# A change to a kernel

A Trainium2 kernel in raw Bass. Each change is traced through the code before it is run; then its result is given, and at the end why.

## The inputs

From the reference program:

~~~python
D_MODEL = 1024
BATCH = 1
SEQ = 128
DEPTH = 2
DEC_BATCH = 1
DEC_SEQ = 512
PAST_LEN = 128
GRID_W = 64
Q_BLOCK = 128
EPS = 1e-6
ROPE_THETA = 10000.0
N_MLA = (DEPTH + 1) // 2
N_GQA = DEPTH // 2
MLA_HEADS = 16
MLA_NOPE = 64
MLA_ROPE = 32
MLA_V = 64
Q_LORA = 384
KV_LORA = 256
KV_DIM = KV_LORA + MLA_ROPE
MLA_SCALE = 1.0 / math.sqrt(MLA_NOPE + MLA_ROPE)
GQA_HEADS = 16
GQA_KV_HEADS = 4
GQA_GROUP = GQA_HEADS // GQA_KV_HEADS
GQA_HEAD_DIM = 64
GQA_SCALE = 1.0 / math.sqrt(GQA_HEAD_DIM)
N_GROUPS = 4
EXPERTS_PER_GROUP = 4
N_EXPERTS = N_GROUPS * EXPERTS_PER_GROUP
TOP_K = 2
EXPERT_FF = 256
kernel_name = "hybrid_mla_gqa_hmoe_diffusion_step"
_drawn_inputs = setup_inputs
def setup_inputs(seed: int = 0) -> dict:
    key = jax.random.key(seed)
    ks = iter(jax.random.split(key, 40))
    f32 = jnp.float32
    D = D_MODEL
    def nrm(shape, scale):
        return scale * jax.random.normal(next(ks), shape, f32)
    def gain(shape):
        return 1.0 + 0.05 * jax.random.normal(next(ks), shape, f32)
    return {
        "x_prompt": nrm((BATCH, SEQ, D), 1.0),
        "x_sample": nrm((DEC_BATCH, DEC_SEQ, D), 1.0),
        "cache_mla": nrm((DEC_BATCH, N_MLA, PAST_LEN, KV_DIM), 1.0),
        "cache_gqa": nrm((DEC_BATCH, N_GQA, PAST_LEN, 2, GQA_KV_HEADS, GQA_HEAD_DIM), 1.0),
        "c": nrm((DEC_BATCH, D), 1.0),
        "c_ctx": nrm((D,), 1.0),
        "ada_w": nrm((DEPTH, D, 6 * D), 0.5 * D ** -0.5),
        "ada_b": nrm((DEPTH, 6 * D), 0.01),
        "norm_mix": gain((DEPTH, D)),
        "norm_ffn": gain((DEPTH, D)),
        "mla_w_dq": nrm((N_MLA, D, Q_LORA), D ** -0.5),
        "mla_q_norm": gain((N_MLA, Q_LORA)),
        "mla_w_uq": nrm((N_MLA, Q_LORA, MLA_HEADS * (MLA_NOPE + MLA_ROPE)), Q_LORA ** -0.5),
        "mla_w_dkv": nrm((N_MLA, D, KV_DIM), D ** -0.5),
        "mla_kv_norm": gain((N_MLA, KV_LORA)),
        "mla_w_uk": nrm((N_MLA, KV_LORA, MLA_HEADS, MLA_NOPE), KV_LORA ** -0.5),
        "mla_w_uv": nrm((N_MLA, KV_LORA, MLA_HEADS, MLA_V), KV_LORA ** -0.5),
        "mla_w_o": nrm((N_MLA, MLA_HEADS * MLA_V, D), (MLA_HEADS * MLA_V) ** -0.5),
        "gqa_w_qkv": nrm((N_GQA, D, (GQA_HEADS + 2 * GQA_KV_HEADS) * GQA_HEAD_DIM), D ** -0.5),
        "gqa_q_norm": gain((N_GQA, GQA_HEAD_DIM)),
        "gqa_k_norm": gain((N_GQA, GQA_HEAD_DIM)),
        "gqa_w_o": nrm((N_GQA, GQA_HEADS * GQA_HEAD_DIM, D), (GQA_HEADS * GQA_HEAD_DIM) ** -0.5),
        "moe_w_group": nrm((DEPTH, D, N_GROUPS), D ** -0.5),
        "moe_b_group": nrm((DEPTH, N_GROUPS), 0.01),
        "moe_w_expert": nrm((DEPTH, D, N_EXPERTS), D ** -0.5),
        "moe_b_expert": nrm((DEPTH, N_EXPERTS), 0.01),
        "moe_w_gate": nrm((DEPTH, N_EXPERTS, D, EXPERT_FF), D ** -0.5),
        "moe_w_up": nrm((DEPTH, N_EXPERTS, D, EXPERT_FF), D ** -0.5),
        "moe_w_down": nrm((DEPTH, N_EXPERTS, EXPERT_FF, D), EXPERT_FF ** -0.5),
        "final_norm": gain((D,)),
    }
def setup_inputs(seed=0):
    import zlib
    import numpy as np
    out = dict(_drawn_inputs(seed))
    spreads = {}
    factors = {'cache_mla': 4.451,
     'cache_gqa': 5.08,
     'ada_b': 3.662,
     'mla_q_norm': 8.0,
     'gqa_q_norm': 8.0,
     'moe_b_group': 5.744,
     'moe_b_expert': 8.0}
    for name, (base, spread) in spreads.items():
        noise = np.random.default_rng([zlib.crc32(name.encode()), seed]).standard_normal(out[name].shape)
        drawn = base * np.exp(spread * noise) if base else spread * noise
        out[name] = __import__('jax').numpy.asarray(drawn.astype(out[name].dtype))
    for name, factor in factors.items():
        out[name] = (out[name] * factor).astype(out[name].dtype)
    return out
~~~

## The kernel

This version passes the check below. Parts that the changes do not touch are left out, as marked.

~~~python
from contextlib import ExitStack
import numpy as np
import concourse.bass as bass
from concourse import mybir
F32 = mybir.dt.float32
I32 = mybir.dt.int32
ALU = mybir.AluOpType
ACT = mybir.ActivationFunctionType
AX = mybir.AxisListType
ds = bass.ds
P = 128
D = 1024
KD = D // P
NTILE = 5
LAT = NTILE - 1
NKEYT = 6
KEYS = NKEYT * P
LKEYS = 5 * P
# ... lines 19 to 25 left out
KVH, HD = 4, 64
NG, EPG = 4, 4
NE = NG * EPG
NR = NG + NE
FF = 256
TOK = NTILE * P
PAIRS = 2 * TOK
SLOT_TILES = (PAIRS - NE) // P + NE
OVER = SLOT_TILES - NE
CAP = TOK
# ... lines 36 to 38 left out
BANK = 512
# ... lines 40 to 48 left out
PART_ROWS = ((0, 2 * KD), (2 * KD, 6 * KD))
KCH, QCH = KEYS // 2, TOK // 2
# ... lines 51 to 56 left out
ROUNDS = (SLOT_TILES - 2) // 2
LOOPED = 2 * ROUNDS
MASKED = -3.0e38
C_ID, C_ONE, C_TRI, C_CM = 0, P, 2 * P, 3 * P
C_SM = C_CM + LAT * ROPE
C_CG = C_SM + LAT * ROPE
C_SG = C_CG + LAT * HD
C_CQ = C_SG + LAT * HD
C_R4 = C_CQ + TOK
C_TI = C_R4 + NG
C_RND = C_TI + NE
C_OV = C_RND + ROUNDS
C_SEL = C_OV + NTILE
C_EB = C_SEL + NR
# ... lines 71 to 77 stand in the diff
def bmid(ap, n):
    return ap.unsqueeze(1).broadcast_to([ap.shape[0], n, ap.shape[1]])
def blast(ap, n):
    return ap.unsqueeze(2).broadcast_to([ap.shape[0], ap.shape[1], n])
def split(ap, a):
    return ap.rearrange("p (a b) -> p a b", a=a)
# ... lines 84 to 86 left out
ZEROINGS = (ROWS + KD * P - 1) // (KD * P)
R_SH = 0
R_EX = R_SH + NTILE * (NG + 1)
# ... lines 90 to 96 stand in the diff
        return ctx.enter_context(nc.sbuf_tensor(name, [P, cols], dt))
    def split_rows(ap):
        return ap.rearrange("p (a b) -> p a b", b=P)
    sems = {}
    def S(name, layer=None):
        key = name if layer is None else f"{name}_{layer}"
        if key not in sems:
            sems[key] = ctx.enter_context(nc.semaphore(key))
        return sems[key]
    const = sb("const", C_END)
    X = sb("X", NTILE * D)
    colb = sb("colb", VB_END)
    cond = sb("cond", 2 * KD)
# ... lines 110 to 113 left out
    rbias, rw = sb("rbias", 2 * NR), sb("rw", KD * RWC)
# ... lines 115 to 121 left out
    ps = ctx.enter_context(nc.psum_tensor("ps", [P, 8 * BANK], F32))
# ... lines 123 to 125 left out
    ident, ones, tri = const[:, C_ID:C_ID + P], const[:, C_ONE:C_ONE + P], const[:, C_TRI:C_TRI + P]
    def bank(b, n=BANK, at=0):
        return ps[:, b * BANK + at:b * BANK + at + n]
    def ring(at, n):
        return arena[:, at:at + n]
    def ar(at, n):
        return arena[:, RING + at:RING + at + n]
# ... lines 133 to 135 left out
    ada_slot = (ring(10240, KD * AW), ring(13312, KD * AW), ring(0, KD * AW), ring(3072, KD * AW))
    gate_a = ar(17664, 2 * D)
    y_rows = ring(0, NTILE * D)
    w_dq, w_dkv, w_uk, w_uv = ar(0, KD * QL), ar(3072, KD * KV), ar(15232, 2 * D), ar(19008, 2 * D)
    m_key, m_ql, m_rope, kvn_row = ar(17280, NKEYT * KV), ar(25216, 2 * QL), ar(25984, 2 * ROPE), ar(9216, KVL)
    x_junk, m_junk = ar(13312, D), ar(5376, QL + KVL)
    m_V, m_kT, m_qT = ar(0, NKEYT * D), ar(6144, 4 * KEYS), ar(9216, 4 * TOK)
    m_ckvT, m_qlT = ar(11776, 2 * KEYS), ar(13312, 3 * TOK)
    g_qT, g_V, g_kT = ar(0, HEADS * TOK), ar(10240, NKEYT * NK), ar(15872, KVH * G_KEYS)
    g_qk, g_a, g_b, g_cache = ar(17664, 2 * (NQ + NK)), ar(20224, NQ + NK), ar(21504, NQ + NK), ar(14848, NK)
    xn = [lambda t, o=o: ar(o + (t % 2) * D, D) for o in (21120, 23040)]
    hT = [lambda t, o=o: ar(o + (2 + t % 2) * D, D) for o in (21120, 23040)]
    Pb = (ar(17280, 2 * LKEYS), ar(17664, 2 * LKEYS))
    PT = (ar(18560, 4 * LKEYS), ar(18944, 4 * LKEYS))
    oT = (ar(21120, PAIR * TOK), ar(21504, PAIR * TOK))
    mod_raw = (ar(26624, AW), ar(26624 + AW, AW))
# ... lines 152 to 158 stand in the diff
    e_g = [ar(2 * D * b, 2 * D) for b in range(4)]
    w_pair = e_r[:, R_W:R_W + 2 * NTILE]
    def step(s):
# ... lines 162 to 168 left out
    def scores(s, keys):
        at = (s % 2) * 2 * BANK
        return split(ps[:, at:at + 2 * BANK], 2)[:, :, 0:keys // 2] if keys > P else split(ps[:, at:at + keys], 1)
    def g_keys_of(j):
        if j == NKEYT - 1:
            return ((0, LKEYS // 2, P, 0),)
        half = LKEYS // 2
        if (j + 1) * P <= half:
            return ((0, j * P, P, 0),)
        if j * P >= half:
            return ((1, j * P - half, P, 0),)
        return ((0, j * P, half - j * P, 0), (1, 0, (j + 1) * P - half, half - j * P))
    def oT_out(it):
        return bank(7, P) if it == 0 else bank(6, P, (it - 1) * P)
    def oT_block(l, m, it, n=1):
        at = m * TOK + it * P
# ... lines 185 to 230 left out
    for l in range(2):
        inputs.append((rbias[:, l * NR + NE:(l + 1) * NR], A["moe_b_group"][l:l + 1, :].broadcast_to([P, NG])))
        inputs.append((rbias[:, l * NR:l * NR + NE], A["moe_b_expert"][l:l + 1, :].broadcast_to([P, NE])))
    block = ctx.enter_context(nc.Block())
    @block.sync
    def _(sp):
# ... lines 237 to 247 left out
        def load_gu(l, t, e):
            s = place[("gu", l, t)][0]
            w = split(ring(s * SLOT, SLOT), KD)
# ... lines 251 to 259 left out
        def load_rows(l, t, u, used=None):
            if used is not None:
                sp.wait_ge(S("xs_used", l), used)
            row = t * CAP if isinstance(t, int) else sp.value_load(first_row[0:1, ds(t, 1)], min_val=0, max_val=SPARE_ROW)
            sp.dma_start(e_xs[:, (u % 2) * D:(u % 2 + 1) * D], slots[ds(row, P), :]).then_inc(S(f"xs_landed{u % 2}", l), 16)
        def expert_of(t):
            return sp.value_load(expert[0:1, ds(t, 1)], min_val=0, max_val=NE - 1)
        def experts(l):
            load_gu(l, 0, 0)
            load_gu(l, 1, 1)
            sp.wait_ge(S("mixed"), NTILE * (l + 1))
# ... lines 271 to 281 stand in the diff
                e, e_next = expert_of(t), expert_of(t + 1)
                sp.wait_ge(S("gu_done", l), t)
                load_gu(l, u + 1, e_next)
                if u + 2 < SLOT_TILES:
                    load_rows(l, t + 2, u, t + 1)
                if u >= 2:
                    sp.wait_ge(S("y_done", l), t - 1 if before is None else before)
                load_dn(l, u, e)
            with sp.Fori(1, ROUNDS) as i:
                with sp.If(i < R):
                    for u in range(2):
                        turn(i * 2 + u, u + 2)
            before = sp.value_load(rounds[0:1, 1:2], min_val=1, max_val=LOOPED - 1)
            for t in range(LOOPED, SLOT_TILES - 1):
                turn(R * 2 + (t - LOOPED), t, before if t == LOOPED else R * 2 + (t - LOOPED - 1))
            e = expert_of(R * 2 + (SLOT_TILES - 1 - LOOPED))
            sp.wait_ge(S("y_done", l), R * 2 + (SLOT_TILES - 2 - LOOPED))
            load_dn(l, SLOT_TILES - 1, e)
            return R
        def after_experts(name, R):
            s, _, n = place[name]
            after_slot(s, n, R)
            return S(f"ring_landed{s}")
        def after_slot(s, n, R):
            kind, l, t = order[n - NSLOT]
            sp.wait_ge(S("gu_done" if kind == "gu" else "y_done", l), R * 2 + (t - LOOPED + 1))
            sp.nop().then_inc(S("slots_used"), 1)
            with sp.Fori(0, ROUNDS) as i:
                with sp.If(i >= R):
# ... lines 311 to 331 left out
        R = experts(0)
        for b in range(3):
            sem = after_experts((f"qkv{b}", 1, 0), R)
            if b == 1:
                sp.wait_ge(S("gathered0"), 32)
            load(sem, slot_of((f"qkv{b}", 1, 0), SLOT), A["gqa_w_qkv"][0], BANK, b * BANK)
# ... lines 338 to 349 left out
    def _(pool):
# ... lines 351 to 354 left out
        for a in range(0, ROWS, KD * P):
            b = min(a + KD * P, ROWS)
            n = (b - a) // P
            pool.dma_start(slots[a:b, :].rearrange("(p r) n -> p r n", r=n), bmid(zeros, n)).then_inc(S("table_zeroed"), 16)
        pool.wait_ge(S("table_zeroed"), 16 * ZEROINGS)
        for l in range(2):
            for t in range(NTILE):
                pool.wait_ge(S("slotted"), NTILE * l + t + 1)
                for c in range(2):
                    pool.indirect_dma_start(
                        slots, bass.IndirectOffsetOnAxis(ap=slot_i[:, 2 * t + c:2 * t + c + 1], axis=0),
                        e_h[:, t * D:(t + 1) * D], None).then_inc(S("rows_scattered", l), 16)
            pool.wait_ge(S("rows_scattered", l), 16 * 2 * NTILE)
# ... lines 368 to 377 left out
    def _(act):
# ... lines 379 to 383 left out
        act.activation(cond[:], colb[:, VB_COND:VB_COND + 2 * KD], ACT.Silu).then_inc(S("cond_ready"), 1)
# ... lines 385 to 391 left out
        def mod_out(j):
# ... lines 393 to 396 left out
            act.activation(raw, ada_bank(j), ACT.Copy).then_inc(S("ada_out"), 1)
# ... lines 398 to 423 left out
        def scale(l, t):
# ... lines 425 to 428 left out
            act.activation(a, a, ACT.Copy, scale=w_pair[:, t:t + 1]).then_inc(S("scaled"), 1)
        def heads(l, hook):
            g = l * STEPS
            for s in range(STEPS + 2):
                if s >= 2:
# ... lines 434 to 438 left out
                    act.activation(ptbuf(l, j, keys), ps[:, 4 * BANK:4 * BANK + keys], ACT.Copy).then_inc(S("pt_ready"), 1)
# ... lines 440 to 446 left out
        def key_out(m, c):
            act.wait_ge(S("made"), len(MAKES) * m + c + 1)
            at = (2 * m % 4) * KEYS + c * KCH
            act.activation(m_kT[0:NOPE, at:at + KCH], bank(7, KCH)[0:NOPE], ACT.Copy).then_inc(S("made_even"), 1)
# ... lines 451 to 471 left out
        def experts(l):
            def hT_out(t):
# ... lines 474 to 476 left out
                if t == LAT:
                    act.wait_ge(S("half_turned"), l + 1)
                    act.activation(hT[:, 0:BANK], bank(0), ACT.Copy).then_inc(S("half_hT"), 1)
                    act.wait_ge(S("h_turned"), NTILE * l + t + 1)
                    act.activation(hT[:, BANK:D], bank(1), ACT.Copy).then_inc(S("hT_out"), 1)
                else:
                    act.wait_ge(S("h_turned"), NTILE * l + t + 1)
                    act.activation(hT, ps[:, 0:D], ACT.Copy).then_inc(S("hT_out"), 1)
            def parts_out(t):
                act.wait_ge(S("logits_part"), NTILE * l + t + 1)
                act.activation(e_LT, bank(2, P), ACT.Copy).then_inc(S("parts_out"), 1)
# ... lines 488 to 492 left out
            for t in range(NTILE + 2):
# ... lines 494 to 497 left out
                if t < LAT:
                    act.wait_ge(S("mix_out"), NTILE * l + t + 1)
                    square(t, e_junk)
                if t == LAT:
                    act.wait_ge(S("half_out"), l + 1)
                    act.activation(e_junk[:, 0:BANK], xt(LAT)[:, 0:BANK], ACT.Square, accum_out=ssq_half[:])
                    act.wait_ge(S("mix_out"), NTILE * (l + 1))
                    act.activation(e_junk[:, BANK:D], xt(LAT)[:, BANK:D], ACT.Square, accum_out=ssq[:, LAT:NTILE]).then_inc(S("squared"), 1)
# ... lines 506 to 519 left out
            def y_out(t, u, r, last=False):
                act.wait_ge(S("y_done", l), t + 1)
                act.wait_ge(S(f"y_stored{u % 2}", l), r * 16 + 16)
                y = e_y[:, (u % 2) * D:(u % 2 + 1) * D]
                act.activation(y, ps[:, 6 * BANK:8 * BANK], ACT.Copy).then_inc(S("y_out", l), 1)
                act.wait_ge(S("y_out", l), t + 2)
# ... lines 526 to 531 stand in the diff
            R = rounds_needed(act, l)
            sil(0, 0)
            with act.Fori(0, ROUNDS) as i:
                with act.If(i < R):
# ... lines 536 to 538 left out
            for k in range(SLOT_TILES - LOOPED):
                if k + 1 < SLOT_TILES - LOOPED:
                    sil(R * 2 + (k + 1), k + 1)
                y_out(R * 2 + k, k, R + k // 2, k >= SLOT_TILES - LOOPED - 2)
# ... lines 543 to 553 left out
        def turned_m(t):
            j = t if t > 0 else 5 if t == 0 else 0
            act.wait_ge(S("turned", 0), t + 2)
            if t >= 0:
                for m in range(3):
                    act.activation(m_qlT[:, m * TOK + t * P:m * TOK + (t + 1) * P], bank(4, P, m * P), ACT.Identity,
                                   scale=colb[:, VB_QN + m:VB_QN + m + 1])
            act.activation(split(m_ckvT, 2)[:, :, j * P:(j + 1) * P], split(bank(5, 2 * P), 2), ACT.Copy)
            for at in (NOPE, QD):
                last = act.activation(split(m_kT[at:at + ROPE], 4)[:, :, j * P:(j + 1) * P], bmid(bank(5, P, 2 * P)[0:ROPE], 4), ACT.Copy)
# ... lines 564 to 580 left out
        def values_out(j):
            act.wait_ge(S("v_made"), j + 1)
            act.activation(m_V[:, j * D:(j + 1) * D], ps[:, 0:2 * BANK], ACT.Copy).then_inc(S("v_even"), 1)
# ... lines 584 to 618 left out
        for t in range(NTILE):
# ... lines 620 to 624 left out
            act.activation(g_V[:, j * NK:(j + 1) * NK], bank(4, NK, NK), ACT.Copy).then_inc(S("proj_out", 1), 1)
# ... lines 626 to 650 left out
    def _(dve):
        def settle():
            dve.drain()
        nc.vector.memset(ps[:, 5 * BANK:8 * BANK], 0.0).then_inc(S("parts_cleared"), 1)
        dve.wait_ge(S("cols_turned"), 1)
        nc.vector.tensor_copy(colb[:], bank(4, VB_END)).then_inc(S("cols_ready"), 1)
        def modulation(l, part):
            n = 2 * l + part + 1
            rows = 2 * (PART_ROWS[part][1] - PART_ROWS[part][0])
# ... lines 660 to 667 left out
            nc.vector.scalar_tensor_tensor(m, m, mod_vec[0:rows, 2 * P:2 * P + 1], mod_vec[0:rows, P:2 * P],
                                           ALU.add, ALU.mult).then_inc(S("mod_ready"), 1)
# ... lines 670 to 673 left out
        def row_stats(name, a, b, batch=0):
            phase, first = STATS[name]
            dve.wait_ge(S("squared"), NTILE * phase + b)
            nc.vector.tensor_scalar(st[:, a:b], ssq[:, a:b], 1.0 / D, EPS, ALU.mult, ALU.add).then_inc(S("mean"), 1)
# ... lines 678 to 697 left out
        def residual(l, it):
# ... lines 699 to 704 left out
            nc.vector.tensor_tensor(xt(it), xt(it), mix, ALU.add).then_inc(S("mix_out"), 1)
# ... lines 706 to 708 left out
        def latent_out(l, m):
            dve.wait_ge(S("pv_done"), (l * PAIR + m) * NTILE + NTILE)
            nc.vector.tensor_copy(oT_block(l, m, 1, LAT), bank(6)).then_inc(S("oT_latent"), 1)
# ... lines 712 to 757 left out
        def post_m(t):
            dve.wait_ge(S("proj_squared", 0), t + 1)
            nc.vector.tensor_scalar(pst[:, 2:3], pst[:, 0:1], 1.0 / QL, EPS, ALU.mult, ALU.add)
            nc.vector.tensor_scalar(pst[:, 3:4], pst[:, 1:2], 1.0 / KVL, EPS, ALU.mult, ALU.add).then_inc(S("proj_mean", 0), 1)
# ... lines 762 to 782 left out
        def post_g(t):
# ... lines 784 to 791 left out
            nc.vector.tensor_scalar(pst[:, 20:40], pst[:, 0:20], 1.0 / HD, EPS, ALU.mult, ALU.add).then_inc(S("proj_mean", 1), 1)
# ... lines 793 to 822 left out
        def values_out(j):
            dve.wait_ge(S("v_made"), j + 1)
            nc.vector.tensor_copy(m_V[:, j * D:(j + 1) * D], ps[:, 2 * BANK:4 * BANK]).then_inc(S("v_odd"), 1)
# ... lines 826 to 836 left out
        def rt(at, cols):
            return e_r[:, at:at + cols]
        G5 = NG + 1
        T_LG, T_SC, T_M, T_MX, T_O = (R_FREE + k for k in (0, NR, 2 * NR, 2 * NR + G5, 2 * NR + 2 * G5))
        T_E2 = T_O + NR
        T_M2, T_MX2, T_O2 = T_E2 + NE, T_E2 + NE + NG, T_E2 + NE + 2 * NG
        T_M12 = T_O2 + NE
        T_TB, T_T2, T_PL, T_D = T_M12 + 2 * NE, T_M12 + 3 * NE, T_M12 + 5 * NE, T_M12 + 5 * NE + 2
        T_END = T_D + NG
        r4 = const[:, C_R4:C_R4 + NG]
        def op(ins):
            settle()
            return ins
        def first_max(oh, v, m, mx, sc, n):
            op(nc.vector.tensor_reduce(m, split(v, n), AX.X, ALU.max))
            op(nc.vector.tensor_tensor(split(sc, n), split(v, n), blast(m, NG), ALU.is_equal))
            op(nc.vector.tensor_tensor(split(sc, n), split(sc, n), bmid(r4, n), ALU.mult))
            op(nc.vector.tensor_reduce(mx, split(sc, n), AX.X, ALU.max))
            op(nc.vector.tensor_tensor(split(oh, n), split(sc, n), blast(mx, NG), ALU.is_equal))
        def pick(l, t):
            lg, o, m = rt(T_LG, NR), rt(T_O, NR), rt(T_M, G5)
            dve.wait_ge(S("logits"), NTILE * l + t + 1)
            op(nc.vector.tensor_tensor(lg, bank(2, NR, P), rbias[:, l * NR:(l + 1) * NR], ALU.add)).then_inc(S("logits_in"), 1)
            first_max(o, lg, m, rt(T_MX, G5), rt(T_SC, NR), G5)
            op(nc.vector.scalar_tensor_tensor(rt(T_E2, NE), o[:, 0:NE], MASKED, lg[:, 0:NE], ALU.mult, ALU.add))
            first_max(rt(T_O2, NE), rt(T_E2, NE), rt(T_M2, NG), rt(T_MX2, NG), rt(T_SC, NE), NG)
            og, m12 = o[:, NE:NR], rt(T_M12, 2 * NE)
            nc.vector.tensor_tensor(split(m12[:, 0:NE], NG), split(o[:, 0:NE], NG), blast(og, EPG), ALU.mult)
            op(nc.vector.tensor_tensor(split(m12[:, NE:], NG), split(rt(T_O2, NE), NG), blast(og, EPG), ALU.mult))
            M = rt(R_M + t * NE, NE)
            op(nc.vector.tensor_tensor(M, m12[:, 0:NE], m12[:, NE:], ALU.add)).then_inc(S("picked"), 1)
            if t == 0:
                nc.vector.tensor_copy(rt(R_BEF + NE, NE), M)
            elif t + 1 < NTILE:
                nc.vector.tensor_tensor(rt(R_BEF + (t + 1) * NE, NE), rt(R_BEF + t * NE, NE), M, ALU.add)
            d = rt(T_D, NG)
            nc.vector.tensor_scalar(rt(R_SH + t * NG, NG), lg[:, NE:NR], m[:, NG:G5], None, ALU.subtract)
            op(nc.vector.tensor_tensor(d, rt(T_M2, NG), m[:, 0:NG], ALU.subtract))
            op(nc.vector.tensor_tensor(d, d, og, ALU.mult))
            last = nc.vector.tensor_reduce(rt(R_SH + NTILE * NG + t, 1), d, AX.X, ALU.add)
            settle()
# ... lines 878 to 888 stand in the diff
                n[0] += cols
                return e_r[:, n[0] - cols:n[0]]
            T5 = NTILE
            over, nt, cs, c2 = new(LAT * NE), new(NE), new(NE), new(NE)
            excl, av = new(NE), new(NE)
            ge1, ge2 = new(OVER * NE), new(OVER * NE)
# ... lines 895 to 901 stand in the diff
                nc.vector.tensor_copy(dst[:, 0:k], src[:, 0:k])
                op(nc.vector.tensor_tensor(dst[:, k:NE], src[:, k:NE], src[:, 0:NE - k], ALU.add))
                src = dst
            index = const[:, C_TI:C_TI + OVER]
            nc.vector.tensor_tensor(split(ge2, OVER), blast(index, NE), bmid(c2, OVER), ALU.is_ge)
            nc.vector.tensor_scalar(need, const[:, C_RND:C_RND + ROUNDS], c2[:, NE - 1:NE], None, ALU.is_lt)
            op(nc.vector.tensor_tensor(excl, c2, nt, ALU.subtract))
            nc.vector.tensor_reduce(te, split(ge2, OVER), AX.X, ALU.add)
            nc.vector.tensor_reduce(rnd, need, AX.X, ALU.add)
            nc.vector.scalar_tensor_tensor(av, excl, -float(P), const[:, C_EA:C_EA + NE], ALU.mult, ALU.add)
            op(nc.vector.tensor_tensor(split(ge1, OVER), blast(index, NE), bmid(excl, OVER), ALU.is_ge))
            op(nc.vector.tensor_tensor(ge1, ge1, ge2, ALU.subtract))
            op(nc.vector.tensor_tensor(split(ge1, OVER), split(ge1, OVER), bmid(av, OVER), ALU.mult))
            nc.vector.tensor_reduce(row, split(ge1, OVER), AX.X, ALU.add)
            op(nc.vector.tensor_scalar(dummy, te, NE - 0.5, None, ALU.is_ge))
            nc.vector.tensor_tensor(row, row, const[:, C_TO:C_TO + OVER], ALU.add)
            op(nc.vector.tensor_tensor(dummy, dummy, const[:, C_DUM:C_DUM + OVER], ALU.mult))
            nc.vector.tensor_scalar(te, te, float(NE - 1), None, ALU.min)
            op(nc.vector.tensor_tensor(row, row, dummy, ALU.add))
            nc.vector.tensor_copy(first_row[:, 0:NE], const[:, C_EB:C_EB + NE])
            nc.vector.tensor_copy(first_row[:, NE:], row)
            nc.vector.tensor_copy(expert[:, 0:NE], const[:, C_TI:C_TI + NE])
            nc.vector.tensor_copy(rounds[:, 0:1], rnd)
            nc.vector.tensor_scalar(rounds[:, 1:2], rnd, 2.0, -1.0, ALU.mult, ALU.add)
            nc.vector.tensor_copy(expert[:, NE:], te).then_inc(S("routed", l), 1)
            ex = rt(R_EX, T5 * (NG + 1))
            dve.wait_ge(S("r_exp", l), 1)
            op(nc.vector.tensor_reduce(den, split(ex[:, 0:T5 * NG], T5), AX.X, ALU.add))
            op(nc.vector.scalar_tensor_tensor(den, ex[:, T5 * NG:], 1.0, den, ALU.add, ALU.mult))
            op(nc.vector.reciprocal(w_pair[:, 0:T5], den))
            op(nc.vector.tensor_tensor(w_pair[:, T5:], w_pair[:, 0:T5], ex[:, T5 * NG:], ALU.mult)).then_inc(S("weighted"), 1)
            settle()
        def experts(l):
# ... lines 935 to 938 left out
            for t in range(LAT):
# ... lines 940 to 942 left out
                settle()
                v = 0 if t == 0 else 1
                h = e_h[:, t * D:(t + 1) * D]
# ... lines 946 to 951 stand in the diff
            pick(l, LAT - 2)
            x, h, b = xt(LAT), e_h[:, LAT * D:NTILE * D], mix_bank(LAT)
            for half in range(2):
                c = slice(half * BANK, (half + 1) * BANK)
                dve.wait_ge(*(S("mixed"), NTILE * (l + 1)) if half else (S("half_mixed"), l + 1))
                nc.vector.tensor_tensor(bank(b + half), bank(b + half), gate_a[:, D + half * BANK:D + (half + 1) * BANK], ALU.mult)
                settle()
                nc.vector.tensor_tensor(x[:, c], x[:, c], bank(b + half), ALU.add).then_inc(S("mix_out" if half else "half_out"), 1)
                settle()
                nc.vector.tensor_tensor(h[:, c], x[:, c], e_row[:, 2 * D:3 * D][:, c], ALU.mult)
            place_rows(l, LAT - 2)
            phase, first = STATS[f"ffn{l}"]
            dve.wait_ge(S("squared"), NTILE * (phase + 1))
            nc.vector.tensor_tensor(ssq[:, LAT:NTILE], ssq[:, LAT:NTILE], ssq_half[:], ALU.add)
            settle()
            row_stats(f"ffn{l}", LAT, NTILE, LAT)
            for half in range(2):
                c = slice(half * BANK, (half + 1) * BANK)
# ... lines 970 to 978 stand in the diff
            def hid(t, u):
                dve.wait_ge(S("sil_ready", l), t + 1)
                c = slice((u % 2) * FF, (u % 2 + 1) * FF)
                nc.vector.tensor_tensor(e_hid[:, c], bank(2 + u % 2, FF, FF), e_sil[:, c], ALU.mult).then_inc(S("hid_ready", l), 1)
# ... lines 983 to 989 stand in the diff
            R = rounds_needed(dve, l)
            with dve.Fori(0, ROUNDS) as i:
                with dve.If(i < R):
                    for u in range(2):
                        hidT(i * 2 + u, u)
                        xsT(i * 2 + (u + 2), u)
                        hid(i * 2 + (u + 1), u + 1)
            for k in range(SLOT_TILES - LOOPED):
                hidT(R * 2 + k, k)
                if k + 2 < SLOT_TILES - LOOPED:
                    xsT(R * 2 + (k + 2), k)
                if k + 1 < SLOT_TILES - LOOPED:
                    hid(R * 2 + (k + 1), k + 1)
        def combine(l, t):
# ... lines 1004 to 1008 left out
            nc.vector.scalar_tensor_tensor(a, b, w_pair[:, NTILE + t:NTILE + t + 1], a, ALU.mult, ALU.add)
# ... lines 1010 to 1012 left out
            nc.vector.tensor_tensor(xt(t), xt(t), a, ALU.add).then_inc(S("combined", l), 1)
# ... lines 1014 to 1039 left out
    def _(pe):
        mm = nc.tensor.matmul
        def turn(out, in_, rows=P):
# ... lines 1043 to 1077 left out
        def mix(l, it, part):
# ... lines 1079 to 1083 left out
            if it >= 2 and part == 0:
                pe.wait_ge(S("mix_out"), l * NTILE + it - 1)
            half, ks = part // 2, range(KD // 2 * (part % 2), KD // 2 * (part % 2 + 1))
# ... lines 1087 to 1140 left out
        def turn_keys_m(t):
# ... lines 1142 to 1150 left out
            turn(ps[0:ROPE, 5 * BANK + 2 * P:5 * BANK + 3 * P], key[:, KVL:KV]).then_inc(S("turned", 0), 1)
# ... lines 1152 to 1213 left out
        def score_m(s):
# ... lines 1215 to 1223 left out
            for c in range(keys // w):
                k = (h % 4) * KEYS + first + c * w
                last = mm(scores(s, keys)[:, c], m_qT[:, at:at + P], m_kT[:, k:k + w], start=True, stop=True)
# ... lines 1227 to 1236 left out
        def experts(l):
            def turn_h(t):
                pe.wait_ge(*(S("half_h"), l + 1) if t == LAT else (S("h_ready"), NTILE * l + t + 1))
                if t:
                    pe.wait_ge(S("hT_out"), NTILE * l + t)
                for k in range(KD):
                    if t == LAT and k == KD // 2:
                        last.then_inc(S("half_turned"), 1)
                        pe.wait_ge(S("h_ready"), NTILE * l + NTILE)
                    last = turn(ps[:, k * P:(k + 1) * P], e_h[:, t * D + k * P:t * D + (k + 1) * P])
                last.then_inc(S("h_turned"), 1)
            def logits_part(t):
                pe.wait_ge(*(S("half_hT"), l + 1) if t == LAT else (S("hT_out"), NTILE * l + t + 1))
                if t:
                    pe.wait_ge(S("logits_in"), NTILE * l + t)
                for r in range(KD // ADA_G):
                    if t == LAT and r:
                        pe.wait_ge(S("hT_out"), NTILE * l + NTILE)
                    for g in range(ADA_G):
                        k = ADA_G * r + g
                        last = mm(bank(2, P)[RWC * g:RWC * (g + 1)], rw[:, k * RWC:(k + 1) * RWC],
                                  e_hT[:, (t % 2) * D + k * P:(t % 2) * D + (k + 1) * P], start=r == 0, stop=r == KD // ADA_G - 1)
                last.then_inc(S("logits_part"), 1)
            def logits(t):
                pe.wait_ge(S("parts_out"), NTILE * l + t + 1)
                mm(bank(2, NR, P), e_LT, const[:, C_SEL:C_SEL + NR], start=True, stop=True).then_inc(S("logits"), 1)
            def rank(t):
                pe.wait_ge(S("picked"), NTILE * l + t + 1)
                M, before = e_r[:, R_M + t * NE:R_M + (t + 1) * NE], e_r[:, R_BEF + t * NE:R_BEF + (t + 1) * NE]
# ... lines 1266 to 1275 stand in the diff
                    if t == 2:
                        pe.wait_ge(S("router_landed", l), 32)
                    logits_part(t - 2)
# ... lines 1279 to 1282 left out
                mix(l, t, 3)
                if t >= 2:
                    rank(t - 2)
                if t >= 1:
# ... lines 1287 to 1299 stand in the diff
                    last = turn(ps[:, k * P:(k + 1) * P], e_xs[:, (u % 2) * D + k * P:(u % 2) * D + (k + 1) * P])
                last.then_inc(S("xs_used", l), 1)
            def gate_up(t, u, more=0, less=0):
                pe.wait_ge(S("xsT_ready", l), t + 1)
# ... lines 1304 to 1309 stand in the diff
            def turn_hid(t, u):
                pe.wait_ge(S("hid_ready", l), t + 1)
                for k in range(2):
                    last = turn(bank(4, P, k * P), e_hid[:, (u % 2) * FF + k * P:(u % 2) * FF + (k + 1) * P])
                last.then_inc(S("hid_turned", l), 1)
            def down(t, u, more=0, less=0):
                pe.wait_ge(S("hidT_ready", l), t + 1)
                pe.wait_ge(S("y_out", l), t + 1)
                wait_landed(pe, ("dn", l, u), more, less)
                w = split(slot_of(("dn", l, u), 2 * D), 2)
                for n in range(2):
                    for k in range(2):
# ... lines 1322 to 1328 stand in the diff
            with pe.Fori(0, ROUNDS) as i:
                with pe.If(i < R):
# ... lines 1331 to 1337 stand in the diff
                turn_hid(R * 2 + k, u)
# ... lines 1339 to 1345 stand in the diff
            s, v, _ = place[(name, 1, 0)]
            return slot_of((name, 1, 0), SLOT), BANK, (S(f"ring_landed{s}"), v)
        projection(1, (of_slot("qkv0"), of_slot("qkv1"), of_slot("qkv2")), turn_keys_g, S("proj_out", 1))
        pe.wait_ge(S("turned_out", 1), NKEYT)
        def score_g(s):
            m, it, h, keys = step(s)
            first, w = (LKEYS // 2, P) if keys == P else (0, keys // 2)
            at, q = (h // 4) * G_KEYS + first, h * TOK + it * P
            for c in range(keys // w):
                half = slice(HD * c, HD * (c + 1))
                last = mm(scores(s, keys)[:, c], g_qT[half, q:q + P], g_kT[half, at:at + w], start=True, stop=True)
# ... lines 1357 to 1359 left out
def constants():
    c = np.zeros((P, C_END), np.float32)
    c[:, C_ID:C_ID + P] = np.eye(P)
    c[:, C_ONE:C_ONE + P] = 1.0
    c[:, C_TRI:C_TRI + P] = np.triu(np.ones((P, P)), 1)
    t = np.arange(LAT * P)
    row, col = (t // GRID_W).astype(np.float32), (t % GRID_W).astype(np.float32)
    for dim, at_c, at_s in ((ROPE, C_CM, C_SM), (HD, C_CG, C_SG)):
        axis = dim // 2
        inv = np.power(np.float32(10000.0), -np.arange(0, axis, 2, dtype=np.float32) / np.float32(axis)).astype(np.float32)
        ang = np.concatenate([row[:, None] * inv, col[:, None] * inv], axis=1)
        for f, at in ((np.cos, at_c), (np.sin, at_s)):
            v = np.repeat(f(ang).astype(np.float32), 2, axis=1).reshape(LAT, P, dim)
            c[:, at:at + LAT * dim] = v.transpose(1, 0, 2).reshape(P, LAT * dim)
    q = np.zeros((P, TOK), np.float32)
    q[0:QD] = SCALE[0]
    lanes = np.concatenate([c[:, at:at + LAT * ROPE].reshape(P, LAT, ROPE).transpose(2, 1, 0).reshape(ROPE, LAT * P)
                            for at in (C_CM, C_SM)])
    q[NOPE:QD, P:] = lanes[0:ROPE] * np.float32(SCALE[0])
    q[QD:P, P:] = lanes[ROPE:] * np.float32(SCALE[0]) * np.where(np.arange(ROPE) % 2, 1, -1).astype(np.float32)[:, None]
    c[:, C_CQ:C_CQ + TOK] = q
    c[:, C_R4:C_R4 + NG] = NG - np.arange(NG)
    c[:, C_TI:C_TI + NE] = np.arange(NE)
    c[:, C_RND:C_RND + ROUNDS] = SLOT_TILES - LOOPED + 2 * np.arange(ROUNDS) - NE
    c[:, C_OV:C_OV + NTILE] = P * np.arange(NTILE)
    for g in range(ADA_G):
        c[RWC * g:RWC * g + NR, C_SEL:C_SEL + NR] = np.eye(NR)
# ... lines 1387 to 1392 stand in the diff
    import concourse.bacc as bacc
    from concourse.bass_utils import run_bass_kernel_spmd
    a = {n: np.ascontiguousarray(np.asarray(x)) for n, x in inputs.items()}
    small = ("c", "c_ctx", "ada_b", "norm_mix", "norm_ffn", "mla_q_norm")
    lay = {n: x for n, x in a.items() if n not in small}
    one, no = np.ones((KD, P), np.float32), np.zeros((KD, 1), np.float32)
    rows = []
    for l in range(2):
        gain = {1: a["norm_mix"][l].reshape(KD, P), 4: a["norm_ffn"][l].reshape(KD, P)}
        for v in range(2):
            for c in range(6):
                bias = a["ada_b"][l].reshape(6, KD, P)[c]
                rows.append(np.concatenate([bias, gain.get(c, one), no + (c in gain)], axis=1))
    lay["vec_m"] = np.ascontiguousarray(np.concatenate(rows))
    lay["vec_b"] = np.concatenate([a["c_ctx"].reshape(-1, P), a["c"].reshape(-1, P), a["mla_q_norm"].reshape(-1, P)])
    uq = a["mla_w_uq"].reshape(QL, HEADS, QD)
    turned = uq[:, :, NOPE:].reshape(QL, HEADS, ROPE // 2, 2)[..., ::-1].reshape(QL, HEADS, ROPE)
    lay["mla_w_uq"] = np.ascontiguousarray(np.concatenate([uq, turned], axis=2).reshape(QL, HEADS * P))
    lay["mla_w_uk"] = a["mla_w_uk"].reshape(KVL, HEADS * NOPE)
    lay["mla_w_uv"] = a["mla_w_uv"].reshape(KVL, HEADS * VD)
    lay["const"] = constants()
    nc = bacc.Bacc("TRN2", target_bir_lowering=False, num_devices=1)
    A = {n: nc.dram_tensor(f"in_{n}", x.shape, mybir.dt.from_np(x.dtype), kind="ExternalInput").ap() for n, x in lay.items()}
    shapes = ((1, P, D), (1, LAT * P, D), (1, 1, P, KV), (1, 1, P, 2, KVH, HD))
# ... lines 1417 to 1421 left out
~~~

## The check

Each version is built for the chip and then run in the instruction-level simulator with its race detector on. The run must end, and the outputs must be finite and agree with the reference within bounds. A version can fail by a data race, a semaphore race, a deadlock, NaN or inf, wrong values, a read of memory that it has not written, or a refusal by the build. The simulator fills memory that was never written with NaN and refuses most reads of bytes that still belong to an earlier tile.

## Change 1, to the kernel above

~~~diff
--- before.py
+++ after.py
@@ -71,7 +71,8 @@
 C_EA = C_EB + NE
 C_TO = C_EA + NE
 C_DUM = C_TO + OVER
-C_END = C_DUM + OVER
+C_IO = C_DUM + OVER
+C_END = C_IO + P
 MODC = 4 * KD
 STATS = {"mix0": (0, 0), "ffn0": (1, 1), "mix1": (2, 6), "ffn1": (3, 9), "end": (4, 14)}
 VB_COND, VB_QN, VB_END = 0, 16, 19
@@ -90,7 +91,8 @@
 R_W = R_EX + NTILE * (NG + 1)
 R_M = R_W + 2 * NTILE
 R_BEF = R_M + NTILE * NE
-R_FREE = R_BEF + NTILE * NE
+R_PL = R_BEF + NTILE * NE
+R_FREE = R_PL + 2 * NTILE
 RWC = 32
 def program(nc, ctx, A, O):
     def sb(name, cols, dt=F32):
@@ -152,7 +154,7 @@
     modg, zeros = ar(27392, ADA_G * P), ar(25216, D)
     vecb = modg[:, 0:P]
     e_h, e_hT, e_junk, e_r, e_row = ar(0, NTILE * D), ar(6144, 2 * D), ar(8192, D), ar(9216, 1024), ar(11776, 4 * D)
-    e_LT = ar(10816, P)
+    e_LT, e_first = ar(10816, P), ar(10944, TOK)
     gate_m, norm_row = ar(11776, 2 * D), ar(13824, D)
     e_xs, e_xsT = ar(17280, 2 * D), ar(19328, 2 * D)
     e_sil, e_hid, e_hidT, e_y = ar(21376, 2 * FF), ar(21888, 2 * FF), ar(22400, 2 * FF), ar(22912, 2 * D)
@@ -271,11 +273,10 @@
             load_dn(l, 0, 0)
             load_gu(l, 2, 2)
             sp.wait_ge(S("rows_scattered", l), 16 * 2 * NTILE)
-            load_rows(l, 0, 0)
             load_rows(l, 1, 1)
+            load_rows(l, 2, 0)
             sp.wait_ge(S("gu_done", l), 1)
             load_dn(l, 1, 1)
-            load_rows(l, 2, 0, 1)
             load_rows(l, 3, 1, 2)
             R = rounds_needed(sp, l)
             def turn(t, u, before=None):
@@ -526,6 +527,9 @@
                 stored = S("last_stored") if last else S(f"y_stored{u % 2}", l)
                 row = act.value_load(first_row[0:1, ds(t, 1)], min_val=0, max_val=SPARE_ROW)
                 act.dma_start(slots[ds(row, P), :], y).then_inc(stored, 16)
+            act.wait_ge(S("xs_used", l), 1)
+            act.activation(e_xsT[:, BANK:D], bank(5), ACT.Copy).then_inc(S("first_half"), 1)
+            act.wait_ge(S("rows_scattered", l), 16 * 2 * NTILE)
             act.drain().then_inc(S("y_out", l), 1)
             for b in range(2):
                 act.drain().then_inc(S(f"y_stored{b}", l), 16)
@@ -878,11 +882,15 @@
             return last
         def place_rows(l, t):
             dve.wait_ge(S("ranked"), NTILE * l + t + 1)
-            m12, tb, t2, pl = rt(T_M12, 2 * NE), rt(T_TB, NE), rt(T_T2, 2 * NE), rt(T_PL, 2)
+            m12, tb, t2, pl = rt(T_M12, 2 * NE), rt(T_TB, NE), rt(T_T2, 2 * NE), rt(R_PL + 2 * t, 2)
             op(nc.vector.tensor_tensor(tb, bank(3, NE, t * NE), const[:, C_EB:C_EB + NE], ALU.add))
             op(nc.vector.tensor_tensor(split(t2, 2), split(m12, 2), bmid(tb, 2), ALU.mult))
             op(nc.vector.tensor_reduce(pl, split(t2, 2), AX.X, ALU.add))
             op(nc.vector.tensor_copy(slot_i[:, 2 * t:2 * t + 2], pl)).then_inc(S("slotted"), 1)
+        def choose_first(t):
+            oh, rows = e_first[:, t * P:(t + 1) * P], const[:, C_IO:C_IO + P]
+            op(nc.vector.tensor_scalar(oh, rows, rt(R_PL + 2 * t, 1), None, ALU.is_equal))
+            op(nc.vector.scalar_tensor_tensor(oh, rows, rt(R_PL + 2 * t + 1, 1), oh, ALU.is_equal, ALU.add)).then_inc(S("first_chosen"), 1)
         def routing(l):
             n = [T_END]
             def new(cols):
@@ -895,7 +903,7 @@
             te, row, dummy = new(OVER), new(OVER), new(OVER)
             need, rnd, den = new(ROUNDS), new(1), new(T5)
             assert n[0] <= 1024, n[0]
-            op(nc.vector.tensor_tensor(split(over, NE), blast(bank(3, NE, T5 * NE), LAT), bmid(const[:, C_OV + 1:C_OV + T5], NE), ALU.is_gt))
+            op(nc.vector.tensor_tensor(split(over, NE), blast(bank(2, NE, P + 2 * NR), LAT), bmid(const[:, C_OV + 1:C_OV + T5], NE), ALU.is_gt))
             op(nc.vector.tensor_reduce(nt, split(over, NE), AX.X, ALU.add))
             src = nt
             for k, dst in ((1, cs), (2, c2), (4, cs), (8, c2)):
@@ -946,6 +954,7 @@
                 nc.vector.tensor_tensor(h, xt(t), e_row[:, 2 * v * D:(2 * v + 1) * D], ALU.mult)
                 if t >= 2:
                     place_rows(l, t - 2)
+                    choose_first(t - 2)
                 row_stats(f"ffn{l}", t, t + 1, t)
                 nc.vector.scalar_tensor_tensor(h, h, rstd[:, t:t + 1], e_row[:, (2 * v + 1) * D:(2 * v + 2) * D],
                                                ALU.mult, ALU.add).then_inc(S("h_ready"), 1)
@@ -970,9 +979,12 @@
                 nc.vector.scalar_tensor_tensor(h[:, c], h[:, c], rstd[:, LAT:NTILE], e_row[:, 3 * D:4 * D][:, c],
                                                ALU.mult, ALU.add).then_inc(S("h_ready") if half else S("half_h"), 1)
             pick(l, NTILE - 2)
+            choose_first(NTILE - 3)
             place_rows(l, NTILE - 2)
             pick(l, NTILE - 1).then_inc(S("shifted", l), 1)
+            choose_first(NTILE - 2)
             place_rows(l, NTILE - 1)
+            choose_first(NTILE - 1)
             def xsT(t, u):
                 dve.wait_ge(S("xs_used", l), t + 1)
                 nc.vector.tensor_copy(e_xsT[:, (u % 2) * D:(u % 2 + 1) * D], ps[:, 0:D]).then_inc(S("xsT_ready", l), 1)
@@ -983,7 +995,9 @@
             def hidT(t, u):
                 dve.wait_ge(S("hid_turned", l), t + 1)
                 nc.vector.tensor_copy(e_hidT[:, (u % 2) * FF:(u % 2 + 1) * FF], bank(4, FF)).then_inc(S("hidT_ready", l), 1)
-            xsT(0, 0)
+            dve.wait_ge(S("first_fed"), l + 1)
+            nc.vector.tensor_copy(e_xsT[:, 0:BANK], bank(4)).then_inc(S("xsT_ready", l), 1)
+            dve.wait_ge(S("counted"), l + 1)
             routing(l)
             hid(0, 0)
             xsT(1, 1)
@@ -1266,10 +1280,19 @@
                 last = mm(bank(3, NE, t * NE), tri, M, start=True, stop=t == 0)
                 if t:
                     last = mm(bank(3, NE, t * NE), ones, before, start=False, stop=True)
+                last.then_inc(S("ranked"), 1)
                 if t == NTILE - 1:
-                    mm(bank(3, NE, NTILE * NE), ones, before, start=True, stop=False)
-                    last = mm(bank(3, NE, NTILE * NE), ones, M, start=False, stop=True)
-                last.then_inc(S("ranked"), 1)
+                    mm(bank(2, NE, P + 2 * NR), ones, before, start=True, stop=False)
+                    mm(bank(2, NE, P + 2 * NR), ones, M, start=False, stop=True).then_inc(S("counted"), 1)
+            def feed_first(t, half):
+                if t == 0 and half == 0:
+                    pe.wait_ge(S("mix_out"), NTILE * l + LAT)
+                pe.wait_ge(S("first_chosen"), NTILE * l + t + 1)
+                for k in range(half * KD // 2, (half + 1) * KD // 2):
+                    last = mm(bank(4, P, k * P), e_h[:, t * D + k * P:t * D + (k + 1) * P], e_first[:, t * P:(t + 1) * P],
+                              start=t == 0 and 2 * k % KD == 0, stop=t == NTILE - 1 and 2 * (k + 1) % KD == 0)
+                if t == NTILE - 1:
+                    last.then_inc(S("xs_used", l) if half else S("first_fed"), 1)
             for t in range(NTILE):
                 mix(l, t, 0)
                 if t >= 2:
@@ -1287,13 +1310,21 @@
                     turn_h(t - 1)
                 if l == 0 and t == 0:
                     turn_mods(1)
+            feed_first(0, 0)
             logits_part(NTILE - 2)
+            feed_first(0, 1)
             logits(NTILE - 2)
             turn_h(NTILE - 1)
             logits_part(NTILE - 1)
             logits(NTILE - 1)
             rank(NTILE - 2)
+            for t in range(1, NTILE - 2):
+                feed_first(t, 0)
+                feed_first(t, 1)
             rank(NTILE - 1)
+            for t in range(NTILE - 2, NTILE):
+                feed_first(t, 0)
+                feed_first(t, 1)
             def turn_rows(t, u, r):
                 pe.wait_ge(S(f"xs_landed{u % 2}", l), r * 16 + 16)
                 for k in range(KD):
@@ -1304,6 +1335,8 @@
                 wait_landed(pe, ("gu", l, u), more, less)
                 w = split(slot_of(("gu", l, u), SLOT), KD)
                 for k in range(KD):
+                    if isinstance(t, int) and k == KD // 2:
+                        pe.wait_ge(S("first_half"), l + 1)
                     last = mm(bank(2 + u % 2), e_xsT[:, (u % 2) * D + k * P:(u % 2) * D + (k + 1) * P], w[:, k],
                               start=k == 0, stop=k == KD - 1)
                 last.then_inc(S("gu_done", l), 1)
@@ -1322,7 +1355,6 @@
                         last = mm(bank(6 + n), e_hidT[:, (u % 2) * FF + k * P:(u % 2) * FF + (k + 1) * P],
                                   w[:, k, n * BANK:(n + 1) * BANK], start=k == 0, stop=k == 1)
                 last.then_inc(S("y_done", l), 1)
-            turn_rows(0, 0, 0)
             gate_up(0, 0)
             turn_rows(1, 1, 0)
             R = rounds_needed(pe, l)
@@ -1331,7 +1363,7 @@
                     for u in range(2):
                         turn_hid(i * 2 + u, u)
                         gate_up(i * 2 + (u + 1), u + 1, i * 32)
-                        turn_rows(i * 2 + (u + 2), u, i + 1)
+                        turn_rows(i * 2 + (u + 2), u, i + u)
                         down(i * 2 + u, u, i * 32)
             for u in range(LOOPED, SLOT_TILES):
                 k = u - LOOPED
@@ -1339,7 +1371,7 @@
                 if u + 1 < SLOT_TILES:
                     gate_up(R * 2 + (k + 1), u + 1, R * 32, ROUNDS * 32)
                 if u + 2 < SLOT_TILES:
-                    turn_rows(R * 2 + (k + 2), u, R + (k // 2 + 1))
+                    turn_rows(R * 2 + (k + 2), u, R + (k + 1) // 2)
                 down(R * 2 + k, u, R * 32, ROUNDS * 32)
         experts(0)
         def of_slot(name):
@@ -1387,6 +1419,7 @@
     c[:, C_EB:C_EB + NE] = CAP * np.arange(NE)
     c[:, C_EA:C_EA + NE] = CAP * np.arange(NE) + P
     c[:, C_TO:C_TO + OVER] = P * np.arange(OVER)
+    c[:, C_IO:C_IO + P] = np.arange(P)
     c[:, C_DUM:C_DUM + OVER] = SPARE_ROW - P * np.arange(OVER)
     return c
 def kernel(**inputs):
~~~

### Trace

1. Hunks, in order.
 - Constants: `C_IO` gives 128 more `const` columns (0..127).
 - Scratch: `R_PL` takes 10 columns of `e_r`.
 - `e_first` is `ar(10944, 640)`.
 - SP: tile 0's row load goes; tiles 1 and 2 load first, tile 2 without an `xs_used` wait.
 - ACT: copies bank 5 to the upper half of `e_xsT`, increments `first_half`, and waits `rows_scattered`.
 - DVE: `place_rows` keeps slots in `R_PL`; `choose_first` is added; `routing` reads counts at bank 2, column 168; `xsT(0, 0)` becomes a copy of bank 4, then a `counted` wait.
 - PE: counts go to bank 2; `feed_first` writes banks 4 and 5; `gate_up` waits `first_half` at k = 4; `turn_rows(0, 0, 0)` goes; the `xs_landed` indices change.
 - Host: the iota is filled in.

2. Space in `e_r`. R_PL = 220 and R_FREE = 230. T_O = 280, T_E2 = 300, T_O2 = 324, T_M12 = 340, T_END = 426. SLOT_TILES = 1264//128 + 16 = 25, OVER = 9, ROUNDS = 11. `routing` adds 64+48+32+288+27+17 = 476, ending at 902, under the assert of 1024. `e_first` spans 10944..11584, between `e_LT` (ends 10944) and `e_row` (11776). The older tenants there, `m_qT` and `g_V`, are attention operands, read by PE before the mix that DVE waits for.

3. Does the one-hot product give tile 0? `tb` is rank plus CAP·e, so slots 0..127 are expert 0's first rows. `e_first[token, j]` is 1 where either slot equals j. The matmul computes `lhsT.T @ rhs`, so `e_h` chunk k against `e_first` yields [feature, slot], the layout that `turn` gave. The iota is written by `c[:, C_IO:C_IO + P] = np.arange(P)`. Unused slots become zeros. Both scalar pointers are [P,1] columns of `R_PL`, drained by `op`. Layout and operands hold.

4. Accumulation flags. `start` is true for t = 0 at k = 0 and k = 4, the first matmul in bank 4 and in bank 5. The Trainium skill's PSUM page says `first_mm` clears the whole bank's bits over the written quadrants, and later matmuls overwrite where bits are clear. So k = 1..3 and 5..7 overwrite at t = 0, and t = 1..4 add. No other group opens in those banks meanwhile, provided that `mix_bank(LAT)` is not 4. That definition is left out; the wait `mix_out >= 5l + 4` fits item 3 using banks 4 and 5.

5. Can the new waits lock? PE at `feed_first(0, 0)` needs `first_chosen` 1 and `mix_out` 4; DVE gives both in its loop by t = 3, served by `rank(0)` and `rank(1)` already issued. Feeds 1 and 2 need `choose_first(2)`, which follows `pick(3)`; `logits(3)` and `rank(3)` precede those feeds. `pick(4)` needs `place_rows(3)`, hence ranked 4, given by `rank(3)`. Feeds 3 and 4 follow `rank(4)`, which releases `place_rows(4)`. No cycle appears.

6. Row-load counts. Tile 2 raises `xs_landed0` to 16, tile 4 to 32; tile 1 raises `xs_landed1` to 16, tile 3 to 32. In the PE loop at i = 0, u = 0: tile 2 waits 16; u = 1: tile 3 waits 32. At i = 5: tile 12 waits 96, the sixth load on that side; tile 13 waits 112, the seventh. Tail at R = 11, k = 0: tile 24 waits 192, the twelfth even load. Tile 3 needs `xs_used` 2, raised by `turn_rows(1)`; `feed_first(4, 1)` supplies the first count. These agree.

7. Does tile 0's output store still follow the scatter? The removed load carried that order. ACT now waits `rows_scattered` at 160 before any `y_out`, which restores it.

8. The e_xsT halves. DVE copies bank 4 after `first_fed`; ACT copies bank 5 after `xs_used` 1. `gate_up(0, 0)` waits `xsT_ready` 1 for k = 0..3, and `first_half` for k = 4..7. `turn_hid` rewrites bank 4 only after `hid_ready`, issued by DVE after its copy. Inputs to the gate matmul are covered.

9. The counts in bank 2. At t = 4, `rank` writes `bank(2, NE, P + 2 * NR)`, columns 168..183, after `picked` 5, so the logits reads of bank 2 are over, and the parts copy was waited for by `logits`. Placement away from bank 3 lets DVE's `place_rows(4)` read bank 3 safely. The write side closes.

10. Who overwrites those counts? `gate_up(0, 0)` writes `bank(2 + u % 2)`, which is all 512 columns of bank 2, with start at k = 0. Its only waits before k = 4 are `xsT_ready >= 1` and the weights' landing. DVE's sequence is:
 `nc.vector.tensor_copy(e_xsT[:, 0:BANK], bank(4)).then_inc(S("xsT_ready", l), 1)`
 `dve.wait_ge(S("counted"), l + 1)`
 `routing(l)`
and routing's first instruction reads `bank(2, NE, P + 2 * NR)`. The increment that releases PE comes from an instruction before that read.

11. Might another wait order it? The weight load of ("gu", l, 0) is issued by SP at the start of `experts`, with no link to routing. `first_half` comes from ACT, which waits only on `xs_used`, and it guards k = 4 onward, not k = 0. PE's next order behind routing is `rounds_needed` or `xsT(1)`, both after `gate_up(0, 0)`. `gate_up` and this part of DVE are printed in full. So the DVE read of columns 168..183 and the PE write of the same bank are unordered, in both layers. Earlier the total sat in bank 3, first overwritten by `gate_up(1)`, which waits `xsT_ready` 2, incremented after routing; that protection is lost for bank 2.

12. Consequences. The PSUM page says TensorE writing and VectorE reading one bank and quadrant together raise a collision, and the ordering must come from a semaphore. If PE wins, the counts are gate activations and the routing tables are wrong; but the missing order exists on every schedule, so a race detector meets it first.

13. Weighing: space, flags, load counts and deadlock tracing close; the mix bank rests on an unseen line. The bank 2 overwrite is followed to a fault and needs no unseen line. The forecast is a data race between `gate_up(0, 0)` and routing's first read in layer 0.

Verdict before the run: it fails with a data race (chance of passing: 6 in 100).

### Result

The version failed with a data race.

~~~text
PsumBankConflict: PSUM bank conflict (core 0): PE WRITE(ps) and the earlier DVE READ(ps) both use PSUM bank 2, partitions 0-31, and nothing orders them: the earlier instruction is DVE instruction #575 and engine PE is only synchronized with DVE instructions through #574.
Prior Instruction I-3911 : DVE TensorTensor wait:S[counted]>=1 out=[dt.float32@arena_set+26026:[[44288, 128], [1, 64]]] in=[dt.float32@ps_set+1192:[[4096, 128], [1, 16], [0, 4]], dt.float32@const_set+1824:[[2026, 128], [0, 16], [1, 4]]] op=AluOpType.is_gt 
Current Instruction I-7567 :  PE Matmult wait:S[ring_landed2]>=32 out=[dt.float32@ps_set+1024:[[4096, 128], [1, 512]]] in=[dt.float32@arena_set+8192:[[44288, 128], [1, 512]], dt.float32@arena_set+35712:[[44288, 128], [1, 128]]] start_tensor_calc=True stop_tensor_calc=False tile_size=(128, 128) tile_position=(0, 0) 
~~~

## Trying a fix

Steps 10 and 11 found this: DVE instruction #575 is routing's read at `ps` byte 1192, while PE's bank 2 matmul at byte 1024 is synchronized only through #574. The repair must signal that read and make `gate_up(0, 0)` wait, leaving the early feed intact.

~~~diff
--- before.py
+++ after.py
@@ -904,5 +904,5 @@
             need, rnd, den = new(ROUNDS), new(1), new(T5)
             assert n[0] <= 1024, n[0]
-            op(nc.vector.tensor_tensor(split(over, NE), blast(bank(2, NE, P + 2 * NR), LAT), bmid(const[:, C_OV + 1:C_OV + T5], NE), ALU.is_gt))
+            op(nc.vector.tensor_tensor(split(over, NE), blast(bank(2, NE, P + 2 * NR), LAT), bmid(const[:, C_OV + 1:C_OV + T5], NE), ALU.is_gt)).then_inc(S("counts_read"), 1)
             op(nc.vector.tensor_reduce(nt, split(over, NE), AX.X, ALU.add))
             src = nt
@@ -1356,4 +1356,5 @@
                                   w[:, k, n * BANK:(n + 1) * BANK], start=k == 0, stop=k == 1)
                 last.then_inc(S("y_done", l), 1)
+            pe.wait_ge(S("counts_read"), l + 1)
             gate_up(0, 0)
             turn_rows(1, 1, 0)
~~~

PE now starts in bank 2 only after routing's first read has completed, in both layers. The read needs `first_fed` and `counted`, both raised by PE before the wait, so no cycle arises; one increment per layer matches `l + 1`. One more semaphore is used. A fault after layer 0's first gate matmul could still be hidden, likeliest around the left-out mix banks, but the row counts and `e_xsT` halves recount cleanly. Chance of passing: 84 in 100.

The patched version passed the check.

The run confirms that ordering `gate_up(0, 0)` behind routing's first read removes the conflict in the simulator; the patched version was not run on a chip. It cures the fault and keeps the early feed; the only overlap that it rules out with that read is the conflict itself. Reading the totals before DVE's bank 4 copy, with the `counted` wait moved ahead of the read, would also order them; that was not run. The try's "byte 1192" and byte 1024 are fp32 element offsets.

## Why change 1 failed

The PSUM page of the Trainium skill decides it: two engines that share a bank and quadrant must be ordered by a semaphore, even at different columns. Before the change, bank 3 held the totals, and its next whole-bank writer waited for `xsT_ready` 2, incremented after routing.

The order is missing on a chip too: that page gives a collision error and mostly wrong read data on overlap, and a late read would route by gate products. Neither version was run on a chip.

The trace in hindsight. Steps 10 and 11 decided it, and step 11 also found the old protection in bank 3. Step 7 goes wrong in saying that ACT's wait restores a lost order: tile 1's row load, which SP issues after `rows_scattered`, still carries it, because PE waits for that load in `turn_rows(1, 1, 0)` before `down(0)` raises `y_done`. ACT's new wait is a second guard. Recounted and holding: column 168, T_END 426, total 902, 25 slot tiles, 11 rounds, landing waits 16, 32, 96, 112 and 192, scatter count 160. Step 4's remark on `mix_bank(LAT)` rested on a left-out line, and step 2's claim about the attention operands' readers was not shown in full. The patched version keeps `e_first`, the feeds into banks 4 and 5, the zero-filled product, the new load counts and the two-engine `e_xsT` copy, so its pass settles those doubts for the simulator; no second fault was named.

To carry over. When a PSUM result moves to another bank, find the next access to that bank and quadrant by another engine, at any column, and check that it waits, directly or through other waits, for an increment that is ordered after the last read of the result. An increment by the same reading engine that comes earlier in its stream does not protect the read.
